# A change to a kernel

A Trainium2 kernel in Tile. Each change is traced through the code before it is run; then its result is given, and at the end why.

## The inputs

From the reference program:

~~~python
D_MODEL = 1024
BATCH = 1
SEQ = 256
DEPTH = 2
GRID_W = 64
Q_BLOCK = 128
N_BRANCHES = 4
BRANCH_WIDTH = 256
A_Q_HEADS = 4
A_KV_HEADS = 2
A_HEAD_DIM = 64
ROPE_THETA = 10000.0
SSM_HEADS = 4
SSM_HEAD_DIM = 64
SSM_GROUPS = 2
SSM_STATE = 128
SSM_CONV = 5
SSM_CHUNK = 128
DIFF_HEADS = 4
DIFF_QK_DIM = 32
DIFF_V_DIM = 64
REL_BUCKETS = 32
REL_MAX_DIST = 128
SGU_GROUPS = 4
SGU_GROUP_DIM = 64
SGU_CHUNK = 128
N_EXPERTS = 16
EC_CAPACITY = 2
D_FF_EXPERT = 1024
PLE_DIM = 256
EPS = 1e-6
IN_SIZES = (
    A_Q_HEADS * A_HEAD_DIM, A_KV_HEADS * A_HEAD_DIM, A_KV_HEADS * A_HEAD_DIM,
    SSM_HEADS * SSM_HEAD_DIM, SSM_HEADS * SSM_HEAD_DIM,
    SSM_GROUPS * SSM_STATE, SSM_GROUPS * SSM_STATE, SSM_HEADS, SSM_HEADS,
    DIFF_HEADS * 2 * DIFF_QK_DIM, DIFF_HEADS * 2 * DIFF_QK_DIM, DIFF_HEADS * DIFF_V_DIM,
    2 * SGU_GROUPS * SGU_GROUP_DIM,
)
IN_WIDTH = sum(IN_SIZES)
CONV_CH = SSM_HEADS * SSM_HEAD_DIM + 2 * SSM_GROUPS * SSM_STATE
~~~

The reference program's inputs, by name, type and shape:

~~~text
x: float32 [1, 256, 1024]
p: float32 [2, 1, 256, 256]
rel_bias: float32 [32, 4]
g_mix: float32 [2, 1024]
w_in: float32 [2, 1024, 2824]
g_qnorm: float32 [2, 64]
g_knorm: float32 [2, 64]
conv_w: float32 [2, 5, 768]
conv_b: float32 [2, 768]
dt_bias_f: float32 [2, 4]
dt_bias_b: float32 [2, 4]
a_log_f: float32 [2, 4]
a_log_b: float32 [2, 4]
d_skip: float32 [2, 4]
g_ssm: float32 [2, 256]
lambda_q1: float32 [2, 32]
lambda_k1: float32 [2, 32]
lambda_q2: float32 [2, 32]
lambda_k2: float32 [2, 32]
g_diff: float32 [2, 64]
g_sgu: float32 [2, 256]
w_spatial: float32 [2, 4, 128, 128]
b_spatial: float32 [2, 4, 128]
w_branch: float32 [2, 4, 256, 1024]
w_branch_gate: float32 [2, 1024, 4096]
w_out: float32 [2, 1024, 1024]
g_moe: float32 [2, 1024]
w_router: float32 [2, 1024, 16]
w_exp_gate: float32 [2, 16, 1024, 1024]
w_exp_up: float32 [2, 16, 1024, 1024]
w_exp_down: float32 [2, 16, 1024, 1024]
g_ple: float32 [2, 1024]
w_ple_gate: float32 [2, 1024, 1024]
w_ple: float32 [2, 256, 1024]
g_final: float32 [1024]
~~~

## The kernel

This version passes the check below. Parts that the changes do not touch are left out, as marked.

~~~python
import collections
import math
from contextlib import ExitStack
import concourse.bass as bass
import concourse.tile as tile
from concourse import mybir
from concourse._compat import with_exitstack
F32 = mybir.dt.float32
F32R = mybir.dt.float32r
AF = mybir.ActivationFunctionType
OP = mybir.AluOpType
AX = mybir.AxisListType
PSUM = bass.MemoryType.PSUM
DRAM = bass.MemoryType.DRAM
L = 2
S = 256
D = 1024
EPS = 1e-6
# ... lines 19 to 22 left out
SPLIT_PRIO = 300
# ... lines 24 to 29 left out
    o, at = {}, 0
# ... lines 31 to 36 left out
SM1, SM1W = offsets([("gmix", 8), ("cw", 30), ("cb", 6), ("gssm", 2), ("gdiff", 1), ("gsgu", 2), ("bsp", 256),
# ... lines 38 to 41 left out
def encoder_kernel(ctx: ExitStack, tc: tile.TileContext, x, w_in, w_bg, w_br, w_out, w_eg, w_eu, w_ed,
                   w_pg, w_ple, sm1, sm2, gfin, cst, ctr, oh, rb, out):
    nc = tc.nc
    cp = ctx.enter_context(tc.tile_pool(name="cp", bufs=1))
# ... lines 46 to 71 left out
    V, A, G, T = (Engine(e, n) for e, n in ((nc.vector, "V"), (nc.scalar, "A"), (nc.gpsimd, "G"), (nc.tensor, "T")))
    def act(o, i, f=AF.Identity, **kw):
        A.activation(o, i, f, **kw)
    def stt(o, a, s, b, op0, op1, **kw):
        V.scalar_tensor_tensor(o, a, s, b, op0=op0, op1=op1, **kw)
    def tts(o, a, s1, s2, op0, op1=None):
        if op1 is None:
            V.tensor_scalar(o, a, s1, None, op0=op0)
        else:
            V.tensor_scalar(o, a, s1, s2, op0=op0, op1=op1)
    def mm_bank():
        return pp.tile([128, 512], F32, tag="mm", name="mm", bufs=4)
    def au_bank():
        return pp.tile([128, 512], F32, tag="au", name="au", bufs=4)
    def m(shape, tag, bufs=1, dt=F32):
        return mp.tile(shape, dt, tag=tag, name=tag, bufs=bufs)
    arena = cp.tile([128, NSLOT * SLOT + 1024], F32, name="arena")
    def cut(base, o, shape):
# ... lines 90 to 92 left out
        elif len(shape) == 3:
            v = v.rearrange("p (a b c) -> p a b c", a=shape[0], b=shape[1])
        return v
    def ar(slot, off, shape):
        return cut(arena, slot * SLOT + off, shape)
# ... lines 98 to 115 left out
    fslot = [ar(i, 0, (SLOT,)) for i in range(NSLOT)]
    WONLY = fslot[12:]
    ring = collections.deque(WONLY)
    RX = {}
    def split_memory(dt):
# ... lines 121 to 123 left out
        RX["xh"], RX["xl"] = t[:, :SLOT], t[:, SLOT:2 * SLOT]
        RX["hi"], RX["lo"] = Rot(t, 2 * SLOT, 3, (1024,)), Rot(t, 2 * SLOT + 3072, 3, (1024,))
    def branch_memory(dt):
# ... lines 127 to 129 left out
        RX["oh"], RX["ol"] = Rot(t, 0, 3, (2, S)), Rot(t, 1536, 1, (2, S))
        RX["ol"].v += r_rows.v
# ... lines 132 to 144 left out
    def done(slot):
        ring.append(slot)
    C = cp.tile([128, CSTW], F32, name="C")
    X = cp.tile([128, 8, S], F32, name="X")
    s1 = cp.tile([128, SM1W], F32, tag="s1", name="s1")
    xv = x.rearrange("(k p) s -> p k s", p=128)
    OHs = ar(7, 1536, (512,))[:32]
# ... lines 152 to 156 left out
    for k in range(0, 8, 4):
        nc.sync.dma_start(w0[:, k:k + 4], w_in[0][:, X0:X0 + 256].rearrange("(k p) n -> p k n", p=128)[:, k:k + 4])
        nc.sync.dma_start(X[:, k:k + 4], xv[:, k:k + 4])
# ... lines 160 to 170 left out
    def load_g2(l):
        v = sm2[l]
        for i in range(2):
            for c in range(2):
                nc.gpsimd.dma_start(g2[64 * i:64 * i + 64, c], bass.AP(
                    tensor=v.tensor, offset=v.offset + SM2["gmoe"][0] + i + c * SM2W, ap=[[2 * SM2W, 64], [2, 4]]))
# ... lines 177 to 186 left out
    ident = cc("id")
    nhalf = cp.tile([128, 16], F32, name="nhalf")
    V.memset(nhalf, -0.5)
    onec = cp.tile([128, 1], F32, name="onec")
    V.memset(onec, 1.0)
    gf = cp.tile([128, 8], F32, name="gf")
    CT = ar(7, 512, (CTRW,))
# ... lines 194 to 199 left out
    rbc = cp.tile([128, S], F32, name="rbc")
    BT = cp.tile([128, 4, 384], F32, name="BT")
    def rel_bias_rows():
        r = []
        for h in range(4):
            ps = au_bank()
            T.matmul(ps, RB[:, h:h + 1].to_broadcast([32, 128]), OHs, start=True, stop=True)
            r.append(r_e().rearrange("p a b -> p (a b)"))
            act(r[h], ps)
        return r
    def rel_bias_tiles():
        scr = dp.tile([4, 128, 512], F32, name="scr")
        for h in range(4):
            G.dma_start(scr[h], bias_rows[h])
            yield
        sa = scr[:]
        G.dma_start(BT, bass.AP(tensor=sa.tensor, offset=sa.offset + 127, ap=[[511, 128], [65536, 4], [1, 384]]))
    def rpow(o, i):
        n = i.shape[-1]
        G.tensor_tensor(o, i, nhalf[:i.shape[0], :n], op=OP.pow)
    class Stat:
        def __init__(self, mem):
            self.sq = cut(mem, 0, (4, 2, S))
            self.ps = None
        def square(self, j):
            act(self.sq[:, j], X[:, 2 * j:2 * j + 2], AF.Square, scale=1.0 / 32)
        def fold(self, j):
            G.tensor_tensor(self.sq[:, 0], self.sq[:, 0], self.sq[:, j], op=OP.add)
        def sum(self, j, last):
            if self.ps is None:
                self.ps = au_bank()
                self.started = False
            for i in range(2):
                for t in range(2):
# ... lines 234 to 242 stand in the diff
    def spread_rstd(rstd, dst):
        ps = au_bank()
        for t in range(2):
            T.matmul(ps[:, t * 128:(t + 1) * 128], rstd[:, t:t + 1].to_broadcast([128, 128]), ident,
                     start=True, stop=True)
        act(dst, ps[:, :S])
    def split(src, shape, prio=SPLIT_PRIO):
        hi = RX["hi"]().rearrange("p (a b) -> p a b", a=shape[0])
        lo = RX["lo"]().rearrange("p (a b) -> p a b", a=shape[0])
        with tc.high_priority(offset=prio):
            act(hi, src)
            V.tensor_tensor(lo, src, hi.bitcast(F32), op=OP.subtract)
        return hi, lo
    def split_x(k, src, g):
        xh, xl = cut(RX["xh"], 0, (8, S)), cut(RX["xl"], 0, (8, S))
        act(xh[:, k], src, scale=g[:, k:k + 1])
        stt(xl[:, k], src, g[:, k:k + 1], xh[:, k].bitcast(F32), OP.mult, OP.subtract)
        return xh, xl
    class Blocks(list):
        def __getitem__(self, i):
            return list.__getitem__(self, i[1] if isinstance(i, tuple) else i)
    def tmm(ps, w, x, K, start=True, stop=True):
        for k in range(K):
            T.matmul(ps, w[0][k], x[0][:, k], start=(start and k == 0), stop=False)
            T.matmul(ps, w[0][k], x[1][:, k], start=False, stop=False)
            T.matmul(ps, w[1][k], x[0][:, k], start=False, stop=(stop and k == K - 1))
    def tchunk(part, ct, ps, xT, start=True, stop=True):
        hi, lo = split(part[:, :, ct * 128:(ct + 1) * 128], (8, 128))
        tmm(ps, [[v[:, k] for k in range(8)] for v in (hi, lo)], xT, 8, start, stop)
    def tslot(wsrc, xT):
        part, slot = load((8, 256), kview(wsrc))
        ps = mm_bank().rearrange("p (i s) -> p i s", i=2)
        for i in range(2):
            tchunk(part, i, ps[:, i], xT)
        done(slot)
        return ps
    def npart(part, k0, K, pss, xT, N):
        xh, xl = xT
        kn = part.shape[1]
        step = 1024 // N
        for a in range(0, kn, step):
            hi, lo = split(part[:, a:a + step], (step, N))
            for kk in range(step):
                k = k0 + a + kk
                for t in range(2):
                    ts = slice(t * 128, (t + 1) * 128)
                    T.matmul(pss[t], xh[:, k, ts], hi[:, kk], start=(k == 0), stop=False)
                    T.matmul(pss[t], xh[:, k, ts], lo[:, kk], start=False, stop=False)
                    T.matmul(pss[t], xl[:, k, ts], hi[:, kk], start=False, stop=(k == K - 1))
# ... lines 292 to 295 left out
    def nchunk512(wsrc, xT):
        pss = [mm_bank(), mm_bank()]
        v = kview(wsrc)
        for a in range(2):
            part, slot = load((4, 512), v[:, 4 * a:4 * a + 4, :])
            npart(part, 4 * a, 8, pss, xT, 512)
            done(slot)
        return pss
    def nchunk256(wsrc, xT):
        pss = [mm_bank()[:, :256], mm_bank()[:, :256]]
        part, slot = load((8, 256), kview(wsrc))
        npart(part, 0, 8, pss, xT, 256)
        done(slot)
        return pss
    def gelu2(v, n):
        w = r_gw()
        act(w, v, AF.Square)
        tts(w, w, 0.044715, 1.0, OP.mult, OP.add)
        V.tensor_tensor(w, w, v, op=OP.mult)
        act(w, w, AF.Tanh, scale=GELU_C)
        stt(v, w, 1.0, v, OP.add, OP.mult)
    def hilo_out(src, scale):
        oh_, ol_ = RX["oh"](), RX["ol"]()
        for ct in range(2):
            sc = scale if not isinstance(scale, bass.AP) else scale[:, ct:ct + 1]
            act(oh_[:, ct], src[:, ct], scale=sc)
            stt(ol_[:, ct], src[:, ct], sc, oh_[:, ct].bitcast(F32), OP.mult, OP.subtract)
        return oh_, ol_
    class Start:
        def __init__(self, l, s1):
            self.g = s1[:, SM1["gmix"][0]:SM1["gmix"][0] + 8]
            self.st = Stat(fslot[11])
            self.p0 = mm_bank()
            if l:
                (self.x, self.xs), self.z = (self.part(l, c) for c in (X0, Z0))
                self.w = [split(self.x[:, :, c * 128:(c + 1) * 128], (8, 128), 0) for c in range(2)]
# ... lines 332 to 334 left out
            self.w = [[RX[n]().rearrange("p (a b) -> p a b", a=8) for n in ("hi", "lo")] for c in range(2)]
        def split_w(self, ks):
            for c, (hi, lo) in enumerate(self.w):
                src = self.x[:, ks, c * 128:(c + 1) * 128]
                act(hi[:, ks], src)
                V.tensor_tensor(lo[:, ks], src, hi[:, ks].bitcast(F32), op=OP.subtract)
# ... lines 341 to 344 left out
        def next_step(self):
            self.zw = split(self.z[0][:, 0:4], (4, 256), 0)
        def split(self, j):
            for k in (2 * j, 2 * j + 1):
                self.xT = split_x(k, X[:, k], self.g)
        def multiply(self, j):
            for k in (2 * j, 2 * j + 1):
                for c in range(2):
                    o, (hi, lo) = self.p0[:, c * 256:(c + 1) * 256], self.w[c]
                    T.matmul(o, hi[:, k], self.xT[0][:, k], start=(k == 0 and c == 0), stop=False)
                    T.matmul(o, hi[:, k], self.xT[1][:, k], start=False, stop=False)
                    T.matmul(o, lo[:, k], self.xT[0][:, k], start=False, stop=(k == 7 and c == 1))
    def mixer(l, s1, s2, first):
# ... lines 358 to 362 left out
        xT = first.xT
# ... lines 364 to 371 left out
        def high(src, shape):
            hi = RX["hi"]().rearrange("p (a b) -> p a b", a=shape[0])
            act(hi, src)
            return hi, RX["lo"]().rearrange("p (a b) -> p a b", a=shape[0]), src
        def low(w):
            V.tensor_tensor(w[1], w[2], w[0].bitcast(F32), op=OP.subtract)
        def t_steps(wsrc, x, result, apart=False):
# ... lines 379 to 387 left out
            def products(i, w):
                if i == 0 or apart:
                    box["ps"] = mm_bank().rearrange("p (i s) -> p i s", i=2)
                tmm(box["ps"][:, 0 if apart else i], [[v[:, k] for k in range(8)] for v in w[:2]], x, 8)
# ... lines 392 to 396 left out
        def n_steps(wsrc, N, result, part=None):
# ... lines 398 to 411 left out
            def products(c, w):
                if c == 0:
                    box["ps"] = [mm_bank()[:, :N], mm_bank()[:, :N]]
                for kk in range(step):
                    k = c * step + kk
                    for t in range(2):
                        ts = slice(t * 128, (t + 1) * 128)
                        o = box["ps"][t]
                        T.matmul(o, xT[0][:, k, ts], w[0][:, kk], start=(k == 0), stop=False)
                        T.matmul(o, xT[0][:, k, ts], w[1][:, kk], start=False, stop=False)
                        T.matmul(o, xT[1][:, k, ts], w[0][:, kk], start=False, stop=(k == 7))
# ... lines 423 to 426 left out
        def conv(c0):
            def result(i, ps):
# ... lines 429 to 431 left out
                V.tensor_tensor(buf[:, 2:258], ps, rbc, op=OP.mult)
                yield
                act(acc, buf[:, 0:256], scale=w[:, ci * 5:ci * 5 + 1], bias=sv("cb")[:, ci:ci + 1])
                act(tmp, buf[:, 1:257], scale=w[:, ci * 5 + 1:ci * 5 + 2])
                G.tensor_tensor(acc, acc, tmp, op=OP.add)
                yield
                for j in range(2, 5):
                    stt(acc, buf[:, j:j + 256], w[:, ci * 5 + j:ci * 5 + j + 1], acc, OP.mult, OP.add)
                yield
                th, o = r_cth(), r_xbc()
                act(th, acc, AF.Tanh, scale=0.5)
                yield
                stt(o, th, 1.0, acc, OP.add, OP.mult)
                xbc[ci] = o
            return result
        z2 = ar(1, 512, (2, S))
        def z_result(ps):
            yield
            for t in range(2):
                act(z2[:, t], ps[t], scale=rstd[:, t:t + 1])
            yield
            th = r_gw().rearrange("p (t c) -> p t c", t=2)
            act(th, z2, AF.Tanh, scale=0.5)
            yield
            stt(z2.rearrange("p t c -> p (t c)"), th.rearrange("p t c -> p (t c)"), 1.0,
                z2.rearrange("p t c -> p (t c)"), OP.add, OP.mult)
        cq, ck, cv = ar(3, 0, (2, S)), ar(3, 512, (2, S)), ar(3, 1024, (2, S))
        def qk(o, scale):
            def result(ps):
                if scale is None:
                    V.tensor_tensor(o, ps, rbc[:, None, :].to_broadcast([128, 2, S]), op=OP.mult)
                else:
                    stt(o, ps, scale, rbc[:, None, :].to_broadcast([128, 2, S]), OP.mult, OP.mult)
                yield
            return result
        def natural(o):
            def result(ps):
                yield
                for t in range(2):
                    act(o[:, t], ps[t], scale=rstd[:, t:t + 1])
# ... lines 472 to 475 left out
        def decays():
            dw = sv("dtw").rearrange("p (k n) -> p k n", k=8)
            V.tensor_tensor(dw, dw,
                            sv("gmix")[:, :, None].to_broadcast([128, 8, 32]), op=OP.mult)
# ... lines 480 to 527 left out
        def scan():
# ... lines 529 to 555 left out
            def decay_rows(i):
# ... lines 557 to 559 left out
                pr = Ps[i] = au_bank()
# ... lines 561 to 571 left out
            def decay(i):
# ... lines 573 to 575 left out
                E_, pr = r_E(), Ps[i]
# ... lines 577 to 581 left out
            def weights(i):
# ... lines 583 to 585 left out
                W_, E_ = r_W(), Es[i]
# ... lines 587 to 590 left out
            def values(h):
                hs = slice(h * 64, (h + 1) * 64)
# ... lines 593 to 725 left out
        def grouped():
# ... lines 727 to 758 left out
            def turned(t):
                ps = mm_bank()
                for i in range(3):
                    T.transpose(ps[:, i * 128:(i + 1) * 128], qr[:, i * 128:(i + 1) * 128], ident)
                yield
                ts = slice(t * 128, (t + 1) * 128)
                act(qT[:, :, ts], ps[:, :256].rearrange("p (r s) -> p r s", r=2))
                act(kT[:, ts], ps[:, 256:384])
                yield
# ... lines 768 to 791 left out
            def exponentials(r):
                for h in (r, r + 2):
# ... lines 794 to 798 left out
                    for qt in range(2):
                        act(e[:, qt], pl[:, qt * 256:(qt + 1) * 256], AF.Exp, scale=0.125, bias=mx[:, qt:qt + 1],
                            accum_out=sm[:, qt:qt + 1])
                    st["e", h] = e, sm
            def scale(r):
                for h in (r, r + 2):
                    e, sm = st["e", h]
                    V.reciprocal(sm, sm)
                    for qt in range(2):
                        tts(e[:, qt], e[:, qt], sm[:, qt:qt + 1], None, OP.mult)
            def turn(r):
                for h in (r, r + 2):
                    ps = st["ps", h] = mm_bank()
                    for kt in range(2):
                        for qt in range(2):
                            T.transpose(ps[:, kt * 256 + qt * 128:kt * 256 + (qt + 1) * 128],
                                        st["e", h][0][:, qt, kt * 128:(kt + 1) * 128], ident)
# ... lines 816 to 826 left out
            stages = (logits, exponentials, scale, turn, spread_out)
# ... lines 828 to 838 left out
        uT, vn = ar(6, 1152, (2, S)), ar(7, 0, (2, S))
        def gelu2(v):
# ... lines 841 to 843 left out
            tts(w, w, 0.044715, 1.0, OP.mult, OP.add)
            V.tensor_tensor(w, w, v, op=OP.mult)
            yield
            act(w, w, AF.Tanh, scale=GELU_C)
            yield
            stt(v, w, 1.0, v, OP.add, OP.mult)
            yield
        def spatial():
# ... lines 852 to 857 left out
            tts(ssd, ssd, 1.0 / 256, 4.0 * EPS, OP.mult, OP.add)
            rpow(ssd, ssd)
            yield
            for t in range(2):
                tts(vn[:, t], vn[:, t], ssd[:, t:t + 1], None, OP.mult)
            yield
            ps = au_bank()
# ... lines 865 to 871 left out
            pd = ar(7, 1536, (2, S))
            for ct in range(2):
                stt(pd[:, ct].rearrange("p (c t) -> p c t", c=2), ps[:, ct * 256:(ct + 1) * 256].rearrange(
                    "p (c t) -> p c t", c=2), sv("gsgu")[:, ct:ct + 1],
                    sv("bsp")[:, None, ct * 128:(ct + 1) * 128].to_broadcast([128, 2, 128]), OP.mult, OP.add)
# ... lines 877 to 883 left out
        mg = ar(11, 0, (8, S))
        TH = {}
        def gates(n, result):
            r = []
            for i in range(4):
                r += t_steps(w_bg[l][:, n * D + i * 256:n * D + (i + 1) * 256], xT, lambda ps, i=i: result(n, i, ps))
            return r
        def gate(n, i, ps):
# ... lines 892 to 894 left out
            V.tensor_tensor(sl, ps, rbc[:, None, :].to_broadcast([128, 2, S]), op=OP.mult)
            yield
            act(sl, sl, AF.Tanh, scale=0.5)
        def widen(n, result):
# ... lines 899 to 907 left out
            def products(c, w):
                box["ps"] = []
                for pr in range(2):
                    ps = mm_bank().rearrange("p (i s) -> p i s", i=2)
                    for i in range(2):
                        cs = slice((pr * 2 + i) * 128, (pr * 2 + i + 1) * 128)
                        tmm(ps[:, i], [[v[:, kk, cs] for kk in range(2)] for v in w[:2]], O[n], 2)
                    box["ps"].append(ps)
            return [(lambda c=c: operands(c), lambda w, c=c: products(c, w), lambda c=c: result(n, c, box["ps"]), n)
                    for c in range(2)]
        def merge(n, c, pss):
            js = [slice(4 * c + 2 * pr, 4 * c + 2 * pr + 2) for pr in range(2)]
            for s_, ps in zip(js, pss):
                o = mg[:, s_] if n == 1 else TH[n][:, s_]
                stt(o, TH[n][:, s_], 1.0, ps, OP.add, OP.mult)
            yield
            if n != 1:
                for s_ in js:
                    G.tensor_tensor(mg[:, s_], mg[:, s_], TH[n][:, s_], op=OP.add)
        def keep(n, c, pss):
# ... lines 928 to 930 left out
            for pr, ps in enumerate(pss):
                act(TH["w"][:, 4 * c + 2 * pr:4 * c + 2 * pr + 2], ps)
        mh = Blocks([RX["oh"].v[i][:, c] for i in range(3) for c in range(2)] +
                    [cut(RX["xh"], 0, (8, S))[:, c] for c in range(2)])
        ml = Blocks([RX["ol"].v[i][:, c] for i in range(3) for c in range(2)] +
                    [cut(RX["xl"], 0, (8, S))[:, c] for c in range(2)])
        def last_gate(n, i, ps):
            yield from gate(n, i, ps)
            yield
            js = slice(2 * i, 2 * i + 2)
            sl, ms = TH[n][:, js], mg[:, js]
            stt(sl, sl, 1.0, TH["w"][:, js], OP.add, OP.mult)
            V.tensor_tensor(ms, ms, sl, op=OP.add)
            h2 = RX["oh"].v[i] if i < 3 else cut(RX["xh"], 0, (2, S))
            l2 = RX["ol"].v[i] if i < 3 else cut(RX["xl"], 0, (2, S))
            act(h2, ms)
            V.tensor_tensor(l2, ms, h2.bitcast(F32), op=OP.subtract)
        gm = s2[:, SM2["gmoe"][0]:SM2["gmoe"][0] + 8]
        wr = s2[:, SM2["wr"][0]:SM2["wr"][0] + 256].rearrange("p (k e) -> p k e", k=8)
        wrg = ar(NSLOT, 0, (8, 32))
        late = {}
        def stream(i, ps):
            if i == 0:
                late["pL"], late["st"] = au_bank(), Stat(fslot[11])
            for ct in (2 * i, 2 * i + 1):
                stt(X[:, ct], ps[:, ct % 2], 0.5, X[:, ct], OP.mult, OP.add)
            yield
            late["st"].square(i)
            if i in (1, 2):
                late["st"].fold(i)
            yield
            if i == 3:
                late["st"].sum(0, False)
                late["st"].sum(3, True)
            for ct in (2 * i, 2 * i + 1):
                T.matmul(late["pL"][(ct % 4) * 32:(ct % 4) * 32 + 32, :S], wrg[:, ct], X[:, ct], start=(ct < 4), stop=(ct >= 4))
        def out_steps():
# ... lines 968 to 988 left out
            def products(c, w):
                if c == 0:
                    box["ps"] = []
                if c < 4:
                    for ct in range(8):
                        if c == 0 and ct % 2 == 0:
                            box["ps"].append(mm_bank().rearrange("p (i s) -> p i s", i=2))
# ... lines 996 to 1003 left out
        def router_weights():
            V.tensor_tensor(wrg, wr, gm[:, :, None].to_broadcast([128, 8, 32]), op=OP.mult)
# ... lines 1006 to 1008 left out
        def more(s, **starts):
            for n, f in starts.items():
                side[len(steps)].append(f)
            steps.extend(s)
        more(n_steps(wl[:, Z0:Z0 + 256], 256, z_result, first.z))
        more(t_steps(wl[:, B0:B0 + 256], xT, conv(2), True), decays=decays)
        more(t_steps(wl[:, CQ0:CQ0 + 256], xT, qk(cq, 32.0 ** -0.5)), scan=scan)
        if l == 0:
            side[3].append(rel_bias_tiles)
            side[12].append(load_s2)
        more(t_steps(wl[:, C0:C0 + 256], xT, conv(4), True))
        more(t_steps(wl[:, CK0:CK0 + 256], xT, qk(ck, None)))
        more(n_steps(wl[:, CV0:CV0 + 256], 256, natural(cv)))
        more(n_steps(wl[:, A0:A0 + 512], 512, natural(aq)))
        more(t_steps(wl[:, U0:U0 + 256], xT, qk(uT, None)))
        more(n_steps(wl[:, V0:V0 + 256], 256, natural(vn)))
        more(gates(1, gate))
        more(gates(2, gate))
        more(widen(1, merge))
        more(gates(0, gate))
        more(widen(2, merge))
        more(widen(0, merge), router_weights=router_weights)
        more(widen(3, keep))
        more(gates(3, last_gate))
        more(out_steps())
        for n, f in ((14, differential), (17, grouped), (21, spatial)):
# ... lines 1035 to 1041 stand in the diff
        fresh, running, sides = [], [], []
        def advance(gens):
            return [g for g in gens if next(g, advance) is not advance]
        late_vector = 0.0
        for c in range(len(steps) + 1):
            v0, t0 = held["V"], held["T"]
            fresh = advance(fresh)
            new = c + ahead
            if new < len(steps):
                w[new] = steps[new][0]()
            if c < len(steps):
                need = steps[c][3] if len(steps[c]) > 3 else None
                if need is not None:
                    while need not in O:
                        sides = advance(sides)
                steps[c][1](w[c])
            running, fresh = advance(running + fresh), []
            if c == len(steps):
                break
            g = steps[c][2]()
            if g is not None:
                fresh.append(g)
            if c == 0:
                spread_rstd(rstd, rbc)
                fresh += [conv(0)(i, first.p0[:, i * 256:(i + 1) * 256]) for i in range(2)]
            sides += [f() for f in side.pop(c, [])]
            kept = []
            for g in sides:
                if late_vector + held["V"] - v0 + 1.1 - (held["T"] - t0) > SLACK:
                    kept.append(g)
# ... lines 1072 to 1081 left out
        return late["pL"], late["st"]
    def moe(l, s2, pL, st, following):
# ... lines 1084 to 1089 left out
        rstd = st.rstd()
        psl = au_bank()
        for t in range(2):
            T.matmul(psl[:, t * NE:(t + 1) * NE], Lg[:, t * 128:(t + 1) * 128], cr("sel").bitcast(F32)[:, :NE], start=True, stop=True)
        ring.extend([fslot[9], fslot[10]])
        wide = split_memory(F32) + branch_memory(F32)
        Xn = cut(wide[3], 0, (2, D))
        for t in range(2):
            for k in range(0, 8, 4):
                pt = mm_bank()
                for kk in range(4):
                    T.transpose(pt[:, kk * 128:(kk + 1) * 128], X[:, k + kk, t * 128:(t + 1) * 128], ident)
# ... lines 1102 to 1108 left out
        V.tensor_reduce(mx, psl[:, :2 * NE].rearrange("p (t e) -> p t e", t=2), axis=AX.X, op=OP.max)
        stt(mx, mx, -1.0, rstd, OP.mult, OP.mult)
        for t in range(2):
            act(lg[:, t], psl[:, t * NE:(t + 1) * NE], AF.Exp, scale=rstd[:, t:t + 1], bias=mx[:, t:t + 1],
                accum_out=sm[:, t:t + 1])
        V.reciprocal(sm, sm)
        V.tensor_tensor(lg, lg, sm[:, :, None].to_broadcast([128, 2, NE]), op=OP.mult)
        ps = au_bank()
        for t in range(2):
            T.transpose(ps[:NE, t * 128:(t + 1) * 128], lg[:, t], ident)
        aT = r_aT()[:NE]
        V.tensor_copy(aT, ps[:NE, :S])
        for _ in range(CAP // 8):
# ... lines 1122 to 1126 left out
        ps = au_bank()
        for t in range(2):
            T.transpose(ps[:, t * NE:(t + 1) * NE], aT[:, t * 128:(t + 1) * 128], ident[:NE, :NE])
        sel = m([128, 2 * NE], "sel", 1, F32R)
        self_ = sel.bitcast(F32)
        tts(sel, ps[:, :2 * NE], 0.0, None, OP.is_lt)
        ps = au_bank()
# ... lines 1134 to 1137 left out
        stt(slot1, ps[:, :2 * NE], 1.0, self_, OP.add, OP.mult)
# ... lines 1139 to 1141 left out
        def jcb(v):
            return v.rearrange("p (j cb) -> p cb j", cb=2)[:, :, :, None].to_broadcast([128, 2, 4, CAP])
        def block(v, k):
            return v[:, k % 2, k // 2]
        def gather(e):
            a, o = r_a(), r_o()
            col = slot1.rearrange("p (t e) -> p t e", t=2)[:, :, e:e + 1].to_broadcast([128, 2, CAP])
            V.tensor_tensor(a, cc("io")[:, None, :].to_broadcast([128, 2, CAP]), col, op=OP.is_equal)
            V.tensor_tensor(o, a, rstd[:, :, None].to_broadcast([128, 2, CAP]), op=OP.mult)
            ps = au_bank()
            for t in range(2):
                for j in range(4):
                    T.matmul(ps[j * 32:(j + 1) * 32, :S], o[:, t], Xn[:, t, j * S:(j + 1) * S], start=(t == 0), stop=(t == 1))
            xn = r_xn()
            act(xn, ps[:, :S])
            ps = au_bank()
            for cb in range(2):
                T.transpose(ps[:, cb * 128:(cb + 1) * 128], xn[:, cb::2], ident)
            v = r_xe()
            V.tensor_tensor(v, ps[:, :S].rearrange("p (cb j s) -> p cb j s", cb=2, j=4),
                            g2[:, :, :, None].to_broadcast([128, 2, 4, CAP]), op=OP.mult)
# ... lines 1163 to 1171 stand in the diff
        def ple_mul():
            pTh, pTl = cut(RX["xh"], 0, (2, S)), cut(RX["xl"], 0, (2, S))
            pT = sv("pT").rearrange("p (c s) -> p c s", c=2)
            act(pTh, pT)
            V.tensor_tensor(pTl, pT, pTh.bitcast(F32), op=OP.subtract)
# ... lines 1177 to 1188 stand in the diff
            take(blocks)
            for i in range(4):
                pgw.append(load((2, 1024), kview(w_pg[l])[:, 2 * i:2 * i + 2], blocks[i]))
# ... lines 1192 to 1211 stand in the diff
            if e is None:
                act(h, ps)
                V.tensor_tensor(l_, ps, h.bitcast(F32), op=OP.subtract)
            else:
                af = AF_[:, e:e + 1]
                act(h, ps, scale=af)
                stt(l_, ps, af, h.bitcast(F32), OP.mult, OP.subtract)
            return h, l_
        def spread(oE, y, pss, start, stop):
            for cb in range(2):
                for j in range(4):
                    js, cs = slice(j * 32, (j + 1) * 32), slice(cb * 128, (cb + 1) * 128)
# ... lines 1224 to 1229 stand in the diff
            ps = au_bank()
            for cb in range(2):
                T.transpose(ps[:, cb * 128:(cb + 1) * 128], y[:, cb * 128:(cb + 1) * 128], ident)
            yT = r_yT()
            V.tensor_tensor(yT, ps[:, :S].rearrange("p (cb j s) -> p cb j s", cb=2, j=4), jcb(gp), op=OP.mult)
# ... lines 1235 to 1244 stand in the diff
                for j in range(4):
                    T.matmul(ps[j * 32:(j + 1) * 32, t * 128:(t + 1) * 128], OH[e][:, t], ident, start=True, stop=True)
            for t in range(2):
                for j in range(4):
                    T.matmul(ps[j * 32:(j + 1) * 32, S:S + 1], OH[e][:, t], lg[:, t, e:e + 1], start=(t == 0), stop=(t == 1))
            oE = r_oE()
            V.tensor_copy(oE, ps[:, :S])
            tts(AF_[:, e:e + 1], ps[:, S:S + 1], 0.5, None, OP.mult)
            return oE
        def expert(e, between):
            pgu = au_bank()
            for i, wsrc in enumerate((w_eg, w_eu)):
                v = pview(wsrc[l, e])
                for a in range(4):
                    wt, slot = load((2, 1024), v[:, a])
                    for kk in range(2):
                        k = 2 * a + kk
                        for j in range(4):
                            T.matmul(pgu[j * 32:(j + 1) * 32, i * 256:(i + 1) * 256], block(XE[e], k),
                                     wt[:, kk, j * 256:(j + 1) * 256], start=(k == 0), stop=(k == 7))
                    done(slot)
                    if i == 0 and a == 2:
                        oE = tokens(e)
                    between(e, 4 * i + a)
            hd = r_hd()
            act(hd, pgu[:, :256], AF.Tanh, scale=0.5)
            stt(hd, hd, 1.0, pgu[:, :256], OP.add, OP.mult)
            V.tensor_tensor(hd, hd, pgu[:, 256:], op=OP.mult)
            ps = au_bank()
            for cb in range(2):
                T.transpose(ps[:, cb * 128:(cb + 1) * 128],
                            hd[:, cb::2] if e < NE - 1 else hd[:, cb * 128:(cb + 1) * 128], ident)
            hT = r_hT().rearrange("p (cb j s) -> p cb j s", cb=2, j=4)
            V.tensor_copy(hT, ps[:, :S].rearrange("p (cb j s) -> p cb j s", cb=2, j=4))
            if e < NE - 6:
                gather(e + 1)
            elif e == NE - 6:
# ... lines 1282 to 1284 left out
            return hT, oE
        def down(e, hT, between):
            pdn = au_bank()
            v = pview(w_ed[l, e])
            for a in range(4):
                wt, slot = load((2, 1024), v[:, a])
                for kk in range(2):
                    k = 2 * a + kk
                    for j in range(4):
                        T.matmul(pdn[j * 32:(j + 1) * 32, :256], block(hT, k), wt[:, kk, j * 256:(j + 1) * 256],
                                 start=(k == 0), stop=(k == 7))
                done(slot)
                if a < 3:
                    between(e, 8 + a)
            return pdn[:, :S]
        def add_rows(y, oE, bank):
            pss = [bank().rearrange("p (i s) -> p i s", i=2) for j in range(4)]
            spread(oE, y, pss, True, True)
            for j in range(4):
                Xv = X[:, 2 * j:2 * j + 2]
                V.tensor_tensor(Xv, Xv, pss[j], op=OP.add)
        late = {}
        def between(e, n):
            if (e, n) in ((13, 4), (13, 6), (13, 8), (13, 9), (13, 10), (14, 1), (14, 3), (14, 5)):
# ... lines 1309 to 1316 stand in the diff
                take([fslot[i] for i in (0, 8, 1, 2)])
            if e == NE - 4:
                split_memory(F32R)
                ple_mul()
            if e == NE - 3:
                late["main"] = ple_main()
                next(late["main"])
            pinned[0] = e == NE - 1
            hT, oE = expert(e, between)
            if e == NE - 1:
                break
            pdn = down(e, hT, between)
            y = halves(pdn, e)
            if e >= NE - 3:
                late["rows"] = through_gate(e, pdn)
                next(late["rows"])
                late["oE"] = oE
            add_rows(y, oE, au_bank if e >= NE - 3 else mm_bank)
        st = Stat(fslot[1])
        v = kview(w_ed[l, NE - 1])
        pcr = au_bank()
        r_yT2 = rot(2, 256, 2, (2, CAP))
        r_yh, r_yl = Rot(RX["xh"], 0, 2, (S,)), Rot(RX["xh"], 512, 2, (S,))
        af = AF_[:, NE - 1:NE]
        Y = {}
        def rows_of(j):
            wt, slot = load((8, 256), v[:, :, j * 256:(j + 1) * 256])
            pdn = au_bank()[:, :S]
            for k in range(8):
                T.matmul(pdn[(k % 4) * 32:(k % 4) * 32 + 32], block(hT, k), wt[:, k], start=(k < 4), stop=(k >= 4))
            done(slot)
            h, l_ = r_yh(), r_yl()
            act(h, pdn, scale=af)
            stt(l_, pdn, af, h.bitcast(F32), OP.mult, OP.subtract)
            Y[j] = h, l_
        def take_up(j):
            ps = au_bank()
            px = au_bank().rearrange("p (i s) -> p i s", i=2)
            for i, y in enumerate(Y[j]):
                for cb in range(2):
                    cs = slice(cb * 128, (cb + 1) * 128)
                    T.matmul(px[:, cb], y[:, cs], oE, start=(cb == 0 and i == 0), stop=(cb == 1 and i == 1))
                    T.matmul(ps[:, cb * 32:(cb + 1) * 32], y[:, cs], cr("sel"), start=(cb == 0 and i == 0),
                             stop=(cb == 1 and i == 1))
            yT = r_yT2()
            V.tensor_tensor(yT, ps[:, :64].rearrange("p (cb s) -> p cb s", cb=2),
                            gp[:, 2 * j:2 * j + 2, None].to_broadcast([128, 2, 32]), op=OP.mult)
            Xv = X[:, 2 * j:2 * j + 2]
            V.tensor_tensor(Xv, Xv, px, op=OP.add)
# ... lines 1366 to 1404 stand in the diff
            done(slot)
        return nxt
    class End:
        def __init__(self):
            self.st = Stat(fslot[11])
            self.o = ar(2, 0, (8, S))
        def split(self, j):
            for k in (2 * j, 2 * j + 1):
                act(self.o[:, k], X[:, k], scale=gf[:, k:k + 1])
        def multiply(self, j):
            self.st.sum(j, j == 3)
        def next_step(self):
            pass
    s2 = smalls2(0)
    split_memory(F32R)
    pinned[0] = True
    bias_rows = rel_bias_rows()
    first = Start(0, s1)
    for j in range(4):
        if j % 2 == 0:
            first.split_w(slice(2 * j, 2 * j + 4))
        first.split(j)
        first.st.square(j)
        first.multiply(j)
        if j:
            first.st.fold(j)
    first.next_step()
    for l in range(L):
        ring = collections.deque([v for v in ring if any(v is w for w in WONLY)])
        assert len(ring) == len(WONLY) - 2
        pL, st = mixer(l, s1, s2, first)
        pinned[0] = False
        if l + 1 < L:
            s1 = smalls(l + 1, G)
        first = moe(l, s2, pL, st, (lambda: Start(l + 1, s1)) if l + 1 < L else End)
        if l + 1 < L:
            s2 = smalls2(l + 1)
    spread_rstd(first.st.rstd(), rbc)
    ov = out.rearrange("(k p) s -> p k s", p=128)
    for k in range(0, 8, 2):
        o = first.o[:, k:k + 2]
        V.tensor_tensor(o, o, rbc[:, None, :].to_broadcast([128, 2, S]), op=OP.mult)
        nc.sync.dma_start(ov[:, k:k + 2], o)
_OUTS = [((1024, 256), 'float32')]
def _constants():
# ... lines 1450 to 1466 left out
    ar = (pos // 64).astype(np.float32)[:, None] * freqs[None, :]
    ac = (pos % 64).astype(np.float32)[:, None] * freqs[None, :]
    cos = np.concatenate([np.cos(ar), np.cos(ar), np.cos(ac), np.cos(ac)], 1)
    sin = np.concatenate([-np.sin(ar), np.sin(ar), -np.sin(ac), np.sin(ac)], 1)
# ... lines 1471 to 1482 left out
def _lay_out(inputs):
    import numpy as np
    f = {k: np.asarray(v) for k, v in inputs.items()}
    s1 = np.zeros((L, 128, SM1W), np.float32)
    s2 = np.zeros((L, 128, SM2W), np.float32)
# ... lines 1488 to 1492 left out
    for l in range(L):
        put(s1, SM1, "gmix", l, cols(f["g_mix"][l]))
        put(s1, SM1, "cw", l, f["conv_w"][l].reshape(5, 6, 128).transpose(2, 1, 0).reshape(128, 30))
        put(s1, SM1, "cb", l, cols(f["conv_b"][l]))
# ... lines 1497 to 1524 left out
def kernel(**inputs):
# ... lines 1526 to 1532 left out
    for name, a in _lay_out(inputs):
        a = _np.ascontiguousarray(a)
        arrays[f"in_{name}_dram"] = a
        args.append(nc.dram_tensor(f"in_{name}_dram", a.shape, _mybir.dt.from_np(a.dtype), kind="ExternalInput").ap())
    for i, (shape, dtype) in enumerate(_OUTS):
        dt = _mybir.dt.from_np(_np.dtype(dtype))
        args.append(nc.dram_tensor(f"out_{i}_dram", shape, dt, kind="ExternalOutput").ap())
# ... lines 1540 to 1544 left out
~~~

## The check

Each version is built for the chip and then run in the instruction-level simulator with its race detector on. The run must end, and the outputs must be finite and agree with the reference within bounds. A version can fail by a data race, a semaphore race, a deadlock, NaN or inf, wrong values, a read of memory that it has not written, or a refusal by the build. The simulator fills memory that was never written with NaN and refuses most reads of bytes that still belong to an earlier tile. Tile gives a tile its slot at its first write; tiles of one tag take their slots in the order in which the code first writes them, while other ready work may be reordered; a deadlock over slots is found when the kernel is built.

## Change 1, to the kernel above

~~~diff
--- before.py
+++ after.py
@@ -234,9 +234,12 @@
                     T.matmul(self.ps[:, t:t + 1], self.sq[:, j, i, t * 128:(t + 1) * 128], onec,
                              start=not self.started, stop=(last and i == 1 and t == 1))
                     self.started = True
-        def rstd(self):
+        def rstd(self, half=False):
             ms = m([128, 2], "ss", 2)
-            tts(ms, self.ps[:, :2], EPS, None, OP.add)
+            if half:
+                tts(ms, self.ps[:, :2], 4.0, 4.0 * EPS, OP.mult, OP.add)
+            else:
+                tts(ms, self.ps[:, :2], EPS, None, OP.add)
             r = m([128, 2], "rstd", 2)
             rpow(r, ms)
             return r
@@ -1035,7 +1038,7 @@
             side[n].append(f)
         ahead = 2
         done(first.xs)
-        first.st.sum(0, True)
+        first.st.sum(3 if l else 0, True)
         rstd = first.st.rstd()
         w = {0: first.zw, 1: steps[1][0]()}
         low(w[1])
@@ -1163,9 +1166,9 @@
             XE[e], OH[e] = v, a
         gather(0)
         ring.extend(wide[:3] + wide[4:])
-        pw = ar(8, 0, (8, S))
+        pw = ar(8, 0, (2, D))
         pgw = []
-        Z = ar(0, 0, (8, S))
+        Z = ar(0, 0, (2, D))
         zp = []
         gp = sv("gple")
         r_y, r_yT = rot(2, 0, 1, (S,)), rot(2, 256, 2, (2, 4, CAP))
@@ -1177,12 +1180,14 @@
             wv, slot = load((2, 1024), kview(w_ple[l]))
             for c in range(2):
                 hi, lo = split(wv[:, :, c * 512:(c + 1) * 512], (2, 512))
-                for pr in range(2):
-                    ps = mm_bank().rearrange("p (i s) -> p i s", i=2)
-                    for i in range(2):
-                        cs = slice((pr * 2 + i) * 128, (pr * 2 + i + 1) * 128)
-                        tmm(ps[:, i], [[v[:, kk, cs] for kk in range(2)] for v in (hi, lo)], (pTh, pTl), 2)
-                    act(pw[:, c * 4 + pr * 2:c * 4 + pr * 2 + 2], ps, scale=0.5)
+                for t in range(2):
+                    ts = slice(t * 128, (t + 1) * 128)
+                    ps = mm_bank()
+                    for kk in range(2):
+                        T.matmul(ps, pTh[:, kk, ts], hi[:, kk], start=(kk == 0), stop=False)
+                        T.matmul(ps, pTh[:, kk, ts], lo[:, kk], start=False, stop=False)
+                        T.matmul(ps, pTl[:, kk, ts], hi[:, kk], start=False, stop=(kk == 1))
+                    act(pw[:, t, c * 512:(c + 1) * 512], ps, scale=0.5)
             done(slot)
         def ple_main():
             blocks = [v for v in ring if not any(v is w for w in WONLY)][:4]
@@ -1192,20 +1197,17 @@
             for k in range(8):
                 xT = split_x(k, X[:, k], gp)
             yield
-            for i in range(4):
-                ps = mm_bank().rearrange("p (i s) -> p i s", i=2)
-                for j in range(2):
-                    cs = slice(i * 256 + j * 128, i * 256 + (j + 1) * 128)
-                    hi, lo = (RX[n]().rearrange("p (a b) -> p a b", a=8) for n in ("hi", "lo"))
-                    with tc.high_priority(offset=SPLIT_PRIO):
-                        for a in range(4):
-                            act(hi[:, 2 * a:2 * a + 2], pgw[a][0][:, :, cs])
-                            V.tensor_tensor(lo[:, 2 * a:2 * a + 2], pgw[a][0][:, :, cs],
-                                            hi[:, 2 * a:2 * a + 2].bitcast(F32), op=OP.subtract)
-                    tmm(ps[:, j], [[v[:, k] for k in range(8)] for v in (hi, lo)], xT, 8, j == 0, False)
-                    if j:
-                        zp.append(ps)
-                    yield
+            zp.extend(mm_bank() for _ in range(4))
+            for k in range(8):
+                hi, lo = split(pgw[k // 2][0][:, k % 2:k % 2 + 1], (1, 1024))
+                for h in range(2):
+                    hs = slice(h * 512, (h + 1) * 512)
+                    for t in range(2):
+                        ts, ps = slice(t * 128, (t + 1) * 128), zp[2 * h + t]
+                        T.matmul(ps, xT[0][:, k, ts], hi[:, 0, hs], start=(k == 0), stop=False)
+                        T.matmul(ps, xT[0][:, k, ts], lo[:, 0, hs], start=False, stop=False)
+                        T.matmul(ps, xT[1][:, k, ts], hi[:, 0, hs], start=False, stop=False)
+                yield
         def halves(ps, e=None):
             o = r_yhl()
             h, l_ = o[:, 0], o[:, 1]
@@ -1224,6 +1226,24 @@
                     for i in range(2):
                         T.matmul(pss[j][:, cb], y[i][js, cs], oE[js, :], start=(start and cb == 0 and i == 0),
                                  stop=(stop and cb == 1 and i == 1))
+        def spread_z(oE, y, stop):
+            for t in range(2):
+                for i in range(2):
+                    for h in range(2):
+                        r = slice(h * 64, (h + 1) * 64)
+                        T.matmul(zp[2 * h + t], oE[r, t * 128:(t + 1) * 128], y[i][r, :], start=False,
+                                 stop=(stop and i == 1))
+        def gate_rows(pcr, yT, k):
+            for h in range(2):
+                g = 64 * h + 32 * (k % 2)
+                T.matmul(pcr[g:g + 32, :], yT, pgw[k // 2][0][:, k % 2, h * 512:(h + 1) * 512],
+                         start=(k < 2), stop=(k >= 6))
+        def gate_halves(pcr):
+            y = RX["hi"]()
+            h, l_ = y[:, :512], y[:, 512:]
+            act(h, pcr)
+            V.tensor_tensor(l_, pcr, h.bitcast(F32), op=OP.subtract)
+            return h, l_
         def through_gate(e, pdn):
             y = r_y()
             act(y, pdn, scale=AF_[:, e:e + 1])
@@ -1235,10 +1255,8 @@
             yield None
             pcr = au_bank()
             for k in range(8):
-                for j in range(4):
-                    T.matmul(pcr[j * 32:(j + 1) * 32, :S], block(yT, k), pgw[k // 2][0][:, k % 2, j * 256:(j + 1) * 256],
-                             start=(k == 0), stop=(k == 7))
-            yield halves(pcr[:, :S])
+                gate_rows(pcr, block(yT, k), k)
+            yield gate_halves(pcr)
         def tokens(e):
             ps = au_bank()
             for t in range(2):
@@ -1309,8 +1327,8 @@
                 next(late["main"])
             elif (e, n) in ((14, 0), (15, 1)):
                 late["yc"] = next(late["rows"])
-            elif (e, n) in ((14, 7), (15, 3)):
-                spread(late["oE"], late["yc"], zp, False, False)
+            elif (e, n) in ((14, 2), (15, 3)):
+                spread_z(late["oE"], late["yc"], False)
         for e in range(NE):
             if e == NE - 5:
                 take(wide[:5])
@@ -1366,39 +1384,42 @@
             st.square(j)
             if j in (1, 2):
                 st.fold(j)
+            if j == 3:
+                st.sum(0, False)
             for cb in range(2):
-                k = 2 * j + cb
-                for i in range(4):
-                    T.matmul(pcr[i * 32:(i + 1) * 32, :S], yT[:, cb], pgw[k // 2][0][:, k % 2, i * 256:(i + 1) * 256],
-                             start=(k == 0), stop=(k == 7))
+                gate_rows(pcr, yT[:, cb], 2 * j + cb)
         rows_of(0)
         for j in range(4):
             if j < 3:
                 rows_of(j + 1)
             take_up(j)
-        st.sum(0, False)
+        G.tensor_tensor(m([128, 2], "ss", 2), onec.to_broadcast([128, 2]), nhalf[:, :2], op=OP.pow)
         st.sum(3, True)
-        yc = halves(pcr[:, :S])
-        rstd = st.rstd()
-        spread(oE, yc, zp, False, True)
+        yc = gate_halves(pcr)
+        rstd = st.rstd(True)
+        spread_z(oE, yc, True)
         nxt = following()
-        spread_rstd(rstd, rbc)
+        def turned(i):
+            ps = au_bank()
+            for cb in range(2):
+                for t in range(2):
+                    T.transpose(ps[:, cb * 256 + t * 128:cb * 256 + (t + 1) * 128],
+                                Z[:, t, i * 256 + cb * 128:i * 256 + (cb + 1) * 128], ident)
+            Xv = X[:, 2 * i:2 * i + 2]
+            V.tensor_tensor(Xv, Xv, ps.rearrange("p (c s) -> p c s", c=2), op=OP.add)
         for i in range(7):
             if i < 4:
-                z = Z[:, 2 * i:2 * i + 2]
-                V.tensor_tensor(z, zp[i], rbc[:, None, :].to_broadcast([128, 2, S]), op=OP.mult)
-                act(z, z, AF.Tanh, scale=0.5)
+                cs, bs = slice(i * 256, (i + 1) * 256), slice((i % 2) * 256, (i % 2 + 1) * 256)
+                for t in range(2):
+                    act(Z[:, t, cs], zp[i // 2 * 2 + t][:, bs], AF.Tanh, scale=rstd[:, t:t + 1])
+                stt(Z[:, :, cs], Z[:, :, cs], 1.0, pw[:, :, cs], OP.add, OP.mult)
+                turned(i)
             if 1 <= i < 5:
-                js = slice(2 * i - 2, 2 * i)
-                stt(Z[:, js], Z[:, js], 1.0, pw[:, js], OP.add, OP.mult)
-                V.tensor_tensor(X[:, js], Z[:, js], X[:, js], op=OP.add)
-            if 2 <= i < 6:
-                nxt.split(i - 2)
-                nxt.st.square(i - 2)
-                if i > 2 and l + 1 < L:
-                    nxt.st.fold(i - 2)
-            if i >= 3:
-                nxt.multiply(i - 3)
+                nxt.split(i - 1)
+                nxt.st.square(i - 1)
+                nxt.multiply(i - 1)
+                if 1 < i and l + 1 < L:
+                    nxt.st.sum(i - 2, False)
             if i == 5:
                 nxt.next_step()
         for w_, slot in pgw:
~~~

### Trace

1. Hunks in order.
- `rstd(half)`: with `half`, `ms = 4*ps + 4*EPS`; tags "ss", "rstd".
- Mixer: `first.st.sum(3 if l else 0, True)`; bank `st.ps`, tag "au".
- `pw`, `Z` become (2, D), token-major; same bytes in slots 8 and 0.
- `ple_mul`: one [128,512] "mm" bank per (c, t).
- `ple_main`: four "mm" banks `zp` first, then eight K steps with `split(..., (1, 1024))`.
- New `spread_z`, `gate_rows`, `gate_halves` (uses `RX["hi"]`).
- `through_gate`, `take_up`: `pcr` filled by `gate_rows`.
- `between`: first spread moves from (14,7) to (14,2).
- Tail: `st.sum(0, False)` moves into `take_up(3)`; a GpSimd pow into an "ss" tile; `turned(i)` ("au"); `nxt` folds become sums.

2. `rstd(True)`: (4·ms + 4·EPS)^-0.5 = 0.5·rstd, the old `rbc` times `scale=0.5`. `zp` now has tokens on partitions, so `rstd[:, t:t+1]` is the matching per-partition scale.

3. `ple_mul`: `pTh[:, kk, ts]` is [128,128], `hi[:, kk]` is [128,512]; the output is tokens of tile t × features c·512.., one bank, `start` at kk=0. It lands in `pw[:, t, c*512:...]`, as `pw[:, :, cs]` later reads it.

4. `ple_main` yields: one after `split_x`, eight in the k loop, as before (4×2); `between` holds eight `next(late["main"])`. k=0 runs at (13,4), k=1..4 at (13,6),(13,8),(13,9),(13,10), k=5..7 at (14,1),(14,3),(14,5). `zp[2h+t]` gets `start=True` at k=0, long before any `spread_z`. Do four live "mm" banks block others? From e=13 `add_rows` takes `au_bank`; the next `mm_bank()` is `Start.p0`, written in `multiply(0)` at i=1. `zp[0]` and `zp[1]` have their last reader in the i=1 activations, which come earlier in the code, so a slot frees.

5. Does `spread_z` at (14,2), between k=5 and k=6, break the group? All its matmuls have `start=False` and all 512 columns have been written, so each adds; order of a sum is free. The last write is `spread_z(oE, yc, True)` with `stop` at i=1 for each bank.

6. `gate_rows` partitions: h=0 gives g=0 (even k) or 32 (odd k); h=1 gives 64 or 96. `start=(k < 2)` hits each quadrant once: k=0 starts 0 and 64, k=1 starts 32 and 96. The Trainium skill (PSUM — Partial Sum Buffer) states that a start clears bits only over the quadrants written, so k=1 leaves k=0's partial alone. Quadrants 0/32 hold even/odd partials of features 0..511, and 64/96 those of 512..1023. `tokens` writes the same one-hot [32, S] into all four quadrants of `oE`, so the 64-row contraction over `oE[r]`, `y[i][r]` sums both partials. Both operands start at partition 0 or 64.

7. Row tiles: the Trainium skill (PSUM — Partial Sum Buffer) warns that different row tiles writing one bank at once collide. In `spread_z` the row tile at 0 writes `zp[0]`/`zp[1]` and the tile at 64 writes `zp[2]`/`zp[3]`: separate tiles, separate banks. The full 128-row k-loop matmuls overlap both tiles' rows, so they are not disjoint tiles.

8. Is `yc`, now in the three-deep `RX["hi"]` ring, overwritten before it is read? Taking H as a ring position: (14,0) `gate_halves` takes H; (14,1) the k=5 split takes H+1; (14,2) `spread_z` reads H; (14,3) takes H+2; (14,5) returns to H after the read in program order, a write Tile orders. The move to (14,2) is what closes this. For (15,1)→(15,3) main is exhausted and no printed line takes "hi". In the tail `spread_z` precedes `following()`, whose splits take two more positions. `RX` is F32R since e=12, the same dtype family as `oE` paired with it before; the definition of `r_oE` and `Rot` is left out.

9. Tail Stat: `square(0)`, `square(1)`+`fold(1)`, `square(2)`+`fold(2)`, `square(3)`, then `sum(0)`, later `sum(3, True)`: chunks 0+1+2 and 3, each once. "au" pressure in `take_up(3)`: live are `pcr`, `ps`, `px`, and `pdn` of `rows_of(3)`, read already. `st.ps` needs one slot; `ps` and `px` are released by the two VectorE lines just above. `pcr` plus three others fits `bufs=4`.

10. New GpSimd pow: `onec.to_broadcast([128, 2])` and `nhalf[:, :2]` are SBUF, memset at the start; output 1^-0.5 = 1 into an "ss" tile never read. It has no PSUM operand. With `bufs=2` the earlier "ss" tile was released by its `rpow`, and the unread tile releases after its write, so `rstd`'s `ms` gets a slot. The Trainium skill does not say whether GpSimd accepts a zero-step free dim here; `rpow` shows only the opcode.

11. Final loop. i=0: columns 0..255, `zp[0]`, `zp[1]` columns 0..255. i=1: columns 256..511 of the same banks. i=2: `zp[2]`, `zp[3]` columns 0..255 = features 512..767. i=3: 768..1023. `turned(i)` puts feature block 2i+cb, token tile t at column cb·256+t·128, matching `(c s)` with c=2 and `X[:, 2i:2i+2]`. `Z` is fully written by the activations before `stt`. ScalarE reads `zp` after the final matmuls, ordered by Tile.

12. `nxt` statistics, l=0: `square(i-1)` for i=1..4 gives 0..3; `sum(i-2)` for i=2,3,4 gives 0,1,2; the mixer adds `sum(3, True)`. `started` is False only for the first matmul; column 1's first write finds its bit clear and overwrites. Layer 0 keeps folds and `sum(0, True)`. For `End`, `multiply(j)` sums j=0..3 after `square(j)`, last at j=3. `split(i-1)` reads X block i-1 after `turned(i-1)`. `nxt.st.ps` now lives across `turned(3)` and into the mixer: two "au" banks of four. `multiply` k=0,c=0 starts `p0`, unchanged.

13. Removed `spread_rstd(rstd, rbc)`: nothing in the tail reads `rbc` now, and the mixer rewrites it at c=0 before its result generators advance. No explicit waits went with it. `Start.w` in the "hi" ring and `xh` writes follow the k-loop reads in program order.

14. Weighing: no step found a certain fault. The riskiest new access is `yc` in `RX["hi"]`, closed by `(14, 2)` preceding the split at (14,5); next are the `zp` accumulation flags, closed by `start=(k == 0)`. What remains is builder acceptance of the 64-row F32R matmuls and the broadcast pow, plus slot scheduling. The forecast is a pass.

Verdict before the run: it passes the check (chance of passing: 77 in 100).

### Result

The version passed the check. It also gave the right result on a Trainium2 chip.

## Why change 1 passed

A near version failed with a data race:

~~~text
PsumBankConflict: PSUM bank conflict (core 0): PE WRITE(mm_5291) and the earlier PE WRITE(mm_5291) both use PSUM bank 4, partitions 0-31, and nothing orders them: the earlier instruction is PE instruction #4063 and engine PE is only synchronized with PE instructions through #4021. PSUM collision: two Tensor Engine matmuls from different row tiles (stationary operands at SBUF partitions 0 and 32, tiling mode 32x128) write the same PSUM bank quadrant (partitions 0-127 and 0-127) without ordering. The PE array runs different row tiles of one tiling mode concurrently; on trn2 this is NRT error 1004 (PSUM_COLLISION) at 4 or more fp32 columns per matmul and silently wrong sums at 1-2 columns.
[cut]
~~~

From that version to this one (the hunks that bear on the fault; 6 others are left out):

~~~diff
--- before.py
+++ after.py
@@ -1229,9 +1229,20 @@
         def spread_z(oE, y, stop):
             for t in range(2):
-                for j in range(4):
-                    js, cs = slice(j * 32, (j + 1) * 32), slice((j % 2) * 256, (j % 2 + 1) * 256)
-                    for i in range(2):
-                        T.matmul(zp[j // 2 * 2 + t][:, cs], oE[js, t * 128:(t + 1) * 128], y[i][js, :], start=False,
-                                 stop=(stop and j % 2 == 1 and i == 1))
+                for i in range(2):
+                    for h in range(2):
+                        r = slice(h * 64, (h + 1) * 64)
+                        T.matmul(zp[2 * h + t], oE[r, t * 128:(t + 1) * 128], y[i][r, :], start=False,
+                                 stop=(stop and i == 1))
+        def gate_rows(pcr, yT, k):
+            for h in range(2):
+                g = 64 * h + 32 * (k % 2)
+                T.matmul(pcr[g:g + 32, :], yT, pgw[k // 2][0][:, k % 2, h * 512:(h + 1) * 512],
+                         start=(k < 2), stop=(k >= 6))
+        def gate_halves(pcr):
+            y = RX["hi"]()
+            h, l_ = y[:, :512], y[:, 512:]
+            act(h, pcr)
+            V.tensor_tensor(l_, pcr, h.bitcast(F32), op=OP.subtract)
+            return h, l_
         def through_gate(e, pdn):
             y = r_y()
~~~

The place most at risk was `spread_z`, where row-tiled matmuls accumulate into the four `zp` banks. The Trainium skill (PSUM — Partial Sum Buffer) states the rule: TensorE writes from different row tiles into one bank and quadrant at the same time collide, and software must order them. The message says the same.

The near version looped `j` over four 32-row tiles and wrote `zp[j // 2 * 2 + t][:, cs]`. For j=0 and j=1 the index is `t` both times, so `oE` rows 0..31 and 32..63 wrote the two column halves of one bank on all 128 partitions. The message does not name source lines, but this is likely the pair: it reports stationary operands at partitions 0 and 32 in mode 32x128. Disjoint columns do not separate such writes.

The passing version writes `zp[2 * h + t]` with `r = slice(h * 64, (h + 1) * 64)`. Rows 0..63 reach only `zp[0]` and `zp[1]`; rows 64..127 reach only `zp[2]` and `zp[3]`. `gate_rows` makes that layout possible: `g = 64 * h + 32 * (k % 2)` puts both partial sums of one feature half inside one 64-row tile, and the contraction adds them.

The older `spread` also uses 32-row tiles. There `pss[j]` gives each tile its own bank.

The trace in hindsight. Step 7 decided it, with step 6 supplying the layout: each 64-row tile in `spread_z` has its own two banks. Step 14 ranked `yc` in `RX["hi"]` as the riskiest access and omitted the row tiles, where the near version failed.

Step 8 rested on the left-out `Rot` and `r_oE`; step 10 assumed no other live "ss" tile in left-out lines. Step 7's remark on the 128-row matmuls was an inference without a cited rule.

The build and simulator run settle acceptance of the 64-row matmuls, the broadcast pow and slot scheduling. The chip run shows a right result. A spread left at (14, 7) with `gate_halves` is not among the runs shown here.

To carry over. When a change regroups PSUM outputs fed by matmuls whose operands are partition slices, tabulate start partition against destination tile for every loop index. Check that no bank and quadrant is written from two row tiles of one tiling mode without ordering, whether or not the columns are disjoint.
